# Forget-gate projection reworked: packed hi/lo weights, two token halves, row copies moved to ScalarE, and the tail after the first feed-forward reordered

A Trainium2 kernel in raw Bass, reviewed for correctness before it was run.

## The reference

~~~python
import math
import jax, jax.numpy as jnp
from jax import lax
import numpy as np
D_MODEL = 1024
BATCH = 1
SEQ = 512
DEPTH = 2
HEAD_DIM = 64
N_GROUPS = D_MODEL // HEAD_DIM
N_MEM_HEADS = 4
N_MIX_HEADS = N_GROUPS - N_MEM_HEADS
D_MIX = N_MIX_HEADS * HEAD_DIM
D_MEM = N_MEM_HEADS * HEAD_DIM
CHUNK = 128
Q_BLOCK = 128
N_MEM_TOKENS = 256
D_FF = 4 * D_MODEL
N_A_LAYERS = DEPTH - DEPTH // 2
N_B_LAYERS = DEPTH // 2
DN_ALPHA = (2 * DEPTH) ** 0.25
DN_BETA = (8 * DEPTH) ** -0.25
LN_EPS = 1e-5
kernel_name = "yoco_gmlp_fox_memory_hybrid"
def layer_norm(x, g, b):
    xf = x.astype(jnp.float32)
    mu = jnp.mean(xf, axis=-1, keepdims=True)
    var = jnp.mean(jnp.square(xf - mu), axis=-1, keepdims=True)
    y = (xf - mu) * lax.rsqrt(var + LN_EPS)
    return (y * g.astype(jnp.float32) + b.astype(jnp.float32)).astype(x.dtype)
def chunked_sgu(u, v, w_s, b_s):
    bsz, s, g, dh = v.shape
    n_chunks = s // CHUNK
    causal = jnp.tril(jnp.ones((CHUNK, CHUNK), dtype=bool))
    w = jnp.where(causal[None], w_s, jnp.zeros_like(w_s))
    vc = v.reshape(bsz, n_chunks, CHUNK, g, dh)
    mixed = jnp.einsum('gts,bnsgd->bntgd', w, vc) + b_s.T[None, None, :, :, None]
    return u * mixed.reshape(bsz, s, g, dh)
def fox_attention(q, k, v, logcum):
    bsz, s, h, dh = q.shape
    n_blk = s // Q_BLOCK
    scale = 1.0 / math.sqrt(dh)
    qb = q.reshape(bsz, n_blk, Q_BLOCK, h, dh).transpose(1, 0, 2, 3, 4)
    cb = logcum.reshape(bsz, h, n_blk, Q_BLOCK).transpose(2, 0, 1, 3)
    kpos = jnp.arange(s)
    def one_block(args):
        qi, ci, i = args
        sc = jnp.einsum('bqhd,bkhd->bhqk', qi, k).astype(jnp.float32) * scale
        sc = sc + ci[..., None] - logcum[:, :, None, :]
        qpos = i * Q_BLOCK + jnp.arange(Q_BLOCK)
        mask = kpos[None, :] <= qpos[:, None]
        sc = jnp.where(mask[None, None], sc, -jnp.inf)
        p = jax.nn.softmax(sc, axis=-1)
        return jnp.einsum('bhqk,bkhd->bqhd', p.astype(v.dtype), v)
    out = lax.map(one_block, (qb, cb, jnp.arange(n_blk)))
    return out.transpose(1, 0, 2, 3, 4).reshape(bsz, s, h, dh)
def memory_attention(qm, mk, mv):
    scale = 1.0 / math.sqrt(qm.shape[-1])
    sc = jnp.einsum('bshd,bmhd->bhsm', qm, mk).astype(jnp.float32) * scale
    p = jax.nn.softmax(sc, axis=-1)
    out = jnp.einsum('bhsm,bmhd->bshd', p.astype(mv.dtype), mv)
    return out.reshape(qm.shape[0], qm.shape[1], D_MEM)
def sq_relu_mlp(x, w_up, w_down):
    h = jnp.square(jax.nn.relu(x @ w_up))
    return h @ w_down
def setup_inputs(seed: int = 0) -> dict:
    key = jax.random.key(seed)
    ks = jax.random.split(key, 20)
    f32 = jnp.float32
    d = D_MODEL
    nrm = lambda k, shp: jax.random.normal(k, shp, f32)
    x = nrm(ks[0], (BATCH, SEQ, d))
    mem = nrm(ks[1], (BATCH, N_MEM_TOKENS, d))
    a_w_in = nrm(ks[2], (N_A_LAYERS, d, 2 * D_MIX + D_MEM)) * d ** -0.5
    a_sgu_ln_g = 1.0 + 0.02 * nrm(ks[3], (N_A_LAYERS, D_MIX))
    a_sgu_ln_b = 0.02 * nrm(ks[4], (N_A_LAYERS, D_MIX))
    a_w_s = nrm(ks[5], (N_A_LAYERS, N_MIX_HEADS, CHUNK, CHUNK)) * (0.5 * CHUNK ** -0.5)
    a_b_s = 1.0 + 0.02 * nrm(ks[6], (N_A_LAYERS, N_MIX_HEADS, CHUNK))
    kv_wk = nrm(ks[7], (d, D_MIX)) * d ** -0.5
    kv_wv = nrm(ks[8], (d, D_MIX)) * d ** -0.5 * DN_BETA
    kv_wf = nrm(ks[9], (d, N_MIX_HEADS)) * d ** -0.5
    kv_w = jnp.concatenate([kv_wk, kv_wv, kv_wf], axis=-1)
    kv_b_f = jnp.linspace(1.0, 6.0, N_MIX_HEADS, dtype=f32) + 0.01 * nrm(ks[10], (N_MIX_HEADS,))
    b_w_q = nrm(ks[11], (N_B_LAYERS, d, D_MIX + D_MEM)) * d ** -0.5
    mk = nrm(ks[12], (DEPTH, d, D_MEM)) * d ** -0.5
    mv = nrm(ks[13], (DEPTH, d, D_MEM)) * d ** -0.5 * DN_BETA
    mem_w_kv = jnp.concatenate([mk, mv], axis=-1)
    w_o = nrm(ks[14], (DEPTH, D_MIX + D_MEM, d)) * (D_MIX + D_MEM) ** -0.5 * DN_BETA
    ln_g = 1.0 + 0.02 * nrm(ks[15], (DEPTH, 2, d))
    ln_b = 0.02 * nrm(ks[16], (DEPTH, 2, d))
    w_up = nrm(ks[17], (DEPTH, d, D_FF)) * d ** -0.5
    w_down = nrm(ks[18], (DEPTH, D_FF, d)) * D_FF ** -0.5 * DN_BETA
    return {"x": x, "mem": mem, "a_w_in": a_w_in, "a_sgu_ln_g": a_sgu_ln_g,
            "a_sgu_ln_b": a_sgu_ln_b, "a_w_s": a_w_s, "a_b_s": a_b_s,
            "kv_w": kv_w, "kv_b_f": kv_b_f, "b_w_q": b_w_q, "mem_w_kv": mem_w_kv,
            "w_o": w_o, "ln_g": ln_g, "ln_b": ln_b, "w_up": w_up, "w_down": w_down}
def reference(x, mem, a_w_in, a_sgu_ln_g, a_sgu_ln_b, a_w_s, a_b_s, kv_w, kv_b_f,
              b_w_q, mem_w_kv, w_o, ln_g, ln_b, w_up, w_down):
    bsz, s, _ = x.shape
    m = mem.shape[1]
    k_sh = v_sh = logcum = None
    for layer in range(DEPTH):
        if layer < N_A_LAYERS:
            z = x @ a_w_in[layer]
            zu = jax.nn.gelu(z[..., :D_MIX])
            zv = layer_norm(jax.nn.gelu(z[..., D_MIX:2 * D_MIX]), a_sgu_ln_g[layer], a_sgu_ln_b[layer])
            qm = z[..., 2 * D_MIX:]
            mix = chunked_sgu(zu.reshape(bsz, s, N_MIX_HEADS, HEAD_DIM),
                              zv.reshape(bsz, s, N_MIX_HEADS, HEAD_DIM),
                              a_w_s[layer], a_b_s[layer]).reshape(bsz, s, D_MIX)
        else:
            if layer == N_A_LAYERS:
                kvf = x @ kv_w
                k_sh = kvf[..., :D_MIX].reshape(bsz, s, N_MIX_HEADS, HEAD_DIM)
                v_sh = kvf[..., D_MIX:2 * D_MIX].reshape(bsz, s, N_MIX_HEADS, HEAD_DIM)
                f_logit = kvf[..., 2 * D_MIX:].astype(jnp.float32) + kv_b_f.astype(jnp.float32)
                logcum = jnp.cumsum(jax.nn.log_sigmoid(f_logit), axis=1).transpose(0, 2, 1)
            j = layer - N_A_LAYERS
            z = x @ b_w_q[j]
            q = z[..., :D_MIX].reshape(bsz, s, N_MIX_HEADS, HEAD_DIM)
            qm = z[..., D_MIX:]
            mix = fox_attention(q, k_sh, v_sh, logcum).reshape(bsz, s, D_MIX)
        mkv = mem @ mem_w_kv[layer]
        mk = mkv[..., :D_MEM].reshape(bsz, m, N_MEM_HEADS, HEAD_DIM)
        mv = mkv[..., D_MEM:].reshape(bsz, m, N_MEM_HEADS, HEAD_DIM)
        mo = memory_attention(qm.reshape(bsz, s, N_MEM_HEADS, HEAD_DIM), mk, mv)
        y = jnp.concatenate([mix, mo], axis=-1) @ w_o[layer]
        x = layer_norm(DN_ALPHA * x + y, ln_g[layer, 0], ln_b[layer, 0])
        x = layer_norm(DN_ALPHA * x + sq_relu_mlp(x, w_up[layer], w_down[layer]),
                       ln_g[layer, 1], ln_b[layer, 1])
    return x
_drawn_inputs = setup_inputs
def setup_inputs(seed=0):
    import zlib
    import numpy as np
    out = dict(_drawn_inputs(seed))
    spreads = {}
    factors = {'mem': 4.469, 'a_sgu_ln_g': 28.711, 'a_sgu_ln_b': 29.714, 'a_b_s': 8.0, 'mem_w_kv': 3.627}
    for name, (base, spread) in spreads.items():
        noise = np.random.default_rng([zlib.crc32(name.encode()), seed]).standard_normal(out[name].shape)
        drawn = base * np.exp(spread * noise) if base else spread * noise
        out[name] = __import__('jax').numpy.asarray(drawn.astype(out[name].dtype))
    for name, factor in factors.items():
        out[name] = (out[name] * factor).astype(out[name].dtype)
    return out
~~~

## The kernel before

This version passed the check below.

Parts that the change does not touch are left out, as marked.

~~~python
from contextlib import ExitStack
import concourse.bass as bass
from concourse import mybir
from concourse.alu_op_type import AluOpType as ALU
ACT = mybir.ActivationFunctionType
AX = mybir.AxisListType
F32 = mybir.dt.float32
F32R = mybir.dt.float32r
P = 128
HALF = P // 2
MASKED = -1.0e37
LN_EPS = 1e-5
class Pos:
    def __init__(self, base, trip=None, step=0):
        self.base, self.trip, self.step = base, trip, step
    def at(self, off=0, mul=1):
        n = self.base * mul + off
        return n if self.trip is None else self.trip * (self.step * mul) + n
    def half(self, off=0):
        n = (self.base + off) // 2
        return n if self.trip is None else self.trip * (self.step // 2) + n
    def plus(self, off):
# ... lines 23 to 31 left out
def trunk_kernel(nc, x, mem, a_w_in, a_sgu_ln_g, a_sgu_ln_b, a_w_s, a_b_s, kv_w, kv_b_f, b_w_q,
                 mem_w_kv, w_o, ln_g, ln_b, w_up, w_down, out):
    _, T, D = x.shape
    M = mem.shape[1]
    KT = D // P
    TT = T // P
    MT = M // P
    HEADS = a_w_s.shape[1]
    PAIRS = HEADS // 2
    DMIX = HEADS * HALF
    MEMPAIRS = (D - DMIX) // P
    FF = w_up.shape[2]
    FT = FF // P // 2
    SCALE = float(HALF) ** -0.5
    ALPHA = float(2 * w_up.shape[0]) ** 0.25
    assert (T, D, M, HEADS, FF) == (512, 1024, 256, 12, 4096) and a_w_s.shape[2] == P
    B_MEM = [[0, 1, 2, 3], [26, 27, 92, 93]]
    G_MEM = [[0, 1, 2, 3], [30, 31, 82, 83]]
    B_AV = G_AV = 4
    B_AQ = G_AQ = 10
    B_AU = G_AU = 12
    B_WO, G_WO = [18, 114], [18, 104]
    B_UP = [[28, 60], [122, 154]]
    G_UP = [[32, 56], [116, 140]]
    B_DN = [[44, 76], [138, 170]]
    G_DN = [[48, 72], [132, 156]]
    B_BQ, G_BQ = 94, 84
    B_FOX, G_FOX = 96, 86
    WHOLE = [4, 6, 4]
    G_LN = [G_WO[0], G_DN[0][1], G_WO[1]]
    SPLIT_UNITS = [24, 25, 90, 91, 120, 121]
    AHEAD_UNITS = [28, 29, 94, None, 124, 125]
    EARLY_UNITS = [26, 27, 28, 29, 30, 31, 92, 93, 94, 122, 123, 124, 125]
    PART0, SQ0, ADD0 = [0, 4, 6], [0, 12, 22], [0, 9, 16]
    HT = T // 2
    STEP_A, STEP_B, STEP_FOX, STEP_LAST = 0, 2, 3, 8
    T_MEM, T_MV, T_AV, T_PAR, T_WS = [0, 31], [4, 35], 5, 11, 12
    T_STEP = [15, 20]
    LATE = 4
    H_MEM, H_MV, H_WS = [0, 24], [4, 28], 5
    H_STEP = [8, 13]
    Q_MEM, Q_AQ, Q_BQ = [0, 4], 2, 6
    ctx = ExitStack()
    with ctx:
        def psum(name):
            return ctx.enter_context(nc.psum_tensor(name, [P, 512], F32))
        def sem(name):
            return ctx.enter_context(nc.semaphore(name))
        base = [(nc.sbuf_base + 63) // 64 * 64]
        def put(name, shape, dtype, offset=None):
            size = 4
            for n in shape[1:]:
# ... lines 84 to 102 left out
        ones_r = put("ones_r", [P, P], F32R)
        ones_f = put("ones_f", [P, P], F32)
        causal = put("causal", [P, T], F32)
        head_rows = put("head_rows", [P, PAIRS], F32)
        eps = put("eps", [P, 1], F32)
        par_raw = put("par_raw", [64, P], F32)
        par = put("par", [P, 64], F32)
        neg_max = put("neg_max", [P, 16], F32)
        row_sum = put("row_sum", [P, 16], F32)
        inv_sum = put("inv_sum", [P, 16], F32)
        sgu_stats = put("sgu_stats", [P, TT, PAIRS // 2, 6], F32)
        sgu_mv = put("sgu_mv", [P, TT, 2], F32)
        sgu_root = put("sgu_root", [P, TT], F32)
        sgu_rstd = put("sgu_rstd", [P, TT], F32)
        wf_raw = put("wf_raw", [P, KT, HEADS], F32)
        wf_hi = put("wf_hi", [P, KT, HEADS], F32R)
        wf_lo = put("wf_lo", [P, KT, HEADS], F32R)
        bf_row = put("bf_row", [P, HEADS], F32)
        v_tmp = put("v_tmp", [P, 2, T], F32)
        probs = put("probs", [P, 2, T], F32)
        top = base[0] + (128 - base[0]) % 512
        mix_hi = put("mix_hi", [P, KT, T], F32R, top)
        mix_lo = put("mix_lo", [P, KT, T], F32R, top + 16 * K1)
        qm = put("qm", [P, 2 * MEMPAIRS, T], F32R, top + 32 * K1)
        A0 = top + 40 * K1
        u_t = put("u_t", [P, PAIRS, T], F32, A0)
        z_nat = put("z_nat", [P, TT, DMIX], F32, A0 + 12 * K1)
        pa_hi = put("pa_hi", [P, 2, MT, T], F32R, A0 + 24 * K1)
        pa_lo = put("pa_lo", [P, 2, MT, T], F32R, A0 + 32 * K1)
        z_hi = put("z_hi", [P, 2, TT, P], F32R, A0 + 40 * K1)
        gate_even = put("gate_even", [P, 2, 2 * P], F32, A0 + 44 * K1)
        ws_hi = put("ws_hi", [P, HEADS, P], F32R, A0 + 46 * K1)
# ... lines 135 to 265 left out
        def space(b):
# ... lines 267 to 270 left out
            return b.at(-1)
        def tokens(h):
            return slice(h * HT, (h + 1) * HT)
        def part_g(n, h, j):
# ... lines 275 to 385 left out
        def _(pe):
            def products(target, terms, start=True, stop=True):
                for n, (lhs, rhs) in enumerate(terms):
                    last = pe.matmul(target, lhs, rhs, start=start and n == 0,
# ... lines 390 to 394 left out
            def project(b, g, hi, lo, columns=T, order=range(KT), ready=None, parts=(0, KT),
# ... lines 396 to 407 left out
                if parts[1] == KT:
                    last.then_inc(w_used, 1)
            def project_part(b, g, hi, lo, h, order=range(KT), parts=(0, KT), start=True, stop=True):
                own = tokens(h)
                for n in range(*parts):
# ... lines 413 to 439 left out
            def memory_projection(layer, c, parts=(0, KT)):
# ... lines 441 to 443 left out
                project(Pos(B_MEM[layer][c]), Pos(G_MEM[layer][c]), mem_hi[layer], mem_lo[layer], M, parts=parts,
                        ready=ready if c == 0 else None)
            def memory_values(layer):
                for c in range(2, 4):
                    g = Pos(G_MEM[layer][c])
                    pe.wait_ge(proj_free[g.slot], g.half(2))
                transposes(Pos(T_MV[layer]), [v_tmp[:, c, m * P:(m + 1) * P] for m in range(MT) for c in range(2)])
            def scores(s, u):
# ... lines 452 to 468 left out
                elif double(s):
                    if u == 0:
                        for q in range(MEMPAIRS):
                            pe.wait_ge(proj_free[q], (G_BQ + q) // 2 + 1)
                    for own in (2 * head, 2 * head + 1):
                        last = products(bank[:, own % 2 * M:(own % 2 + 1) * M],
# ... lines 475 to 541 left out
                        scores(s, u)
                    if u >= 2:
                        turn(s, u - 2)
                    if not ahead(s):
                        scores(s, u)
                attend(s, 0)
                turn(s, 6)
                filler(8)
                turn(s, 7)
                if s.base == STEP_B:
                    cumulate()
                filler(9)
                attend(s, 1)
                if values is not None:
                    turn_values(s, values)
            def project_two(b, g, n, between=None):
                blocks = (b, g), (b.plus(1), g.plus(1))
                def high(c, k, h):
                    (u, q), own = blocks[c], tokens(h)
                    wh, wl = weights(u)
                    if k == 0 and h == 0:
                        pe.wait_ge(w_split, u.at(1))
                        wait(pe, proj_free[q.slot], q.half())
                    pe.wait_ge(x_hi_ready, KT * (2 * n + 1 + h) + k + 1)
                    products(proj[q.slot][:, own], [(wh[:, k], x_hi[:, k, own]), (wl[:, k], x_hi[:, k, own])], k == 0, False)
                def low(c, k, h):
                    (u, q), own = blocks[c], tokens(h)
                    pe.wait_ge(x_ready, KT * (2 * n + 1 + h) + k + 1)
                    last = products(proj[q.slot][:, own], [(weights(u)[0][:, k], x_lo[:, k, own])], False, k == KT - 1)
                    if k == KT - 1 and h:
                        last.then_inc(w_used, 1)
                for c in range(2):
                    for k in range(KT):
                        high(c, k, 0)
                        if between and (c, k) in between:
                            between[c, k]()
                    for k in range(KT if not between else 0):
                        low(c, k, 0)
                for c in range(2 if between else 0):
                    for k in range(KT):
                        low(c, k, 0)
                for k in range(KT + 2):
                    if k < KT:
                        high(0, k, 1)
                        high(1, k, 1)
                    if k >= 2:
                        low(0, k - 2, 1)
                        if k >= 3:
                            low(1, k - 3, 1)
                low(1, KT - 1, 1)
            out_order = [6, 7, 0, 1, 2, 3, 4, 5]
            def out_start(layer, c, n):
                def ready(n):
                    if layer:
                        pe.wait_ge(mix_ready, 2 * STEP_B + n + 1 if n < 2 else 2 * (STEP_FOX + n - 2) + 2)
                    elif n < 2:
                        pe.wait_ge(mix_ready, 2 * n + 2)
# ... lines 599 to 626 left out
            def shift_sum(n):
                pe.wait_ge(shift_ready, n + 1)
                products(sc[0][:, :], [(ones_r[:, :], shift_in[:, :])]).then_inc(shift_done, 1)
            def layer_sums(n, h, early):
                g = part_g(n, h, KT - 1)
# ... lines 632 to 687 left out
            def feed_forward(layer):
                for half in range(2):
# ... lines 690 to 712 left out
                    def down(b, g, ready=False):
                        for c in range(2):
                            project(b.plus(c), g, h_hi[:, c * KT:(c + 1) * KT], h_lo[:, c * KT:(c + 1) * KT],
                                    ready=(lambda n: pe.wait_ge(h_ready, h0 + c * KT + n + 1)) if ready else None,
                                    start=c == 0, stop=c == 1)
                    if half and layer:
# ... lines 719 to 747 left out
                for j in range(PAIRS):
                    both = slice(2 * j, 2 * j + 2)
                    for c in range(2):
                        wait(pe, sgu_gated, 2 * (j - 1) + c + 1)
                        twice = bs_rows[0:64, both].rearrange("p (a h) t -> p a (h t)", a=1).broadcast_to([64, 2, 2 * P])
                        products(sc[c][:, :].rearrange("p (a x) -> p a x", a=2), [(ones_r[0:64, :], twice)], stop=False)
                        pe.wait_ge(z_ready, j + 1)
                        for n in range(2):
                            own = sc[c][:, n * 2 * P:(n + 1) * 2 * P]
                            zh, zl = z_hi[:, j % 2, 2 * c + n], z_lo[:, j % 2, 2 * c + n]
                            last = products(own, [(zh, ws_hi[:, both]), (zh, ws_lo[:, both]), (zl, ws_hi[:, both])], start=False, stop=n == 1)
                        last.then_inc(sgu_done, 1)
                    out_start(0, 0, j)
                    if j >= 2:
                        out_start(0, 1, j - 2)
            def forget_gate():
                pe.wait_ge(wf_ready, 1)
                terms = []
                for k in range(KT):
                    terms += [(wf_hi[:, k], x_hi[:, k]), (wf_hi[:, k], x_lo[:, k]), (wf_lo[:, k], x_hi[:, k])]
                products(pv[1][0:HEADS, :], terms).then_inc(f_done, 1)
            def turn_forget_gate():
                pe.wait_ge(f_out, 1)
                for t in range(TT):
                    last = pe.transpose(pv[1][:, t * HEADS:(t + 1) * HEADS], f_turned[0:HEADS, t * P:(t + 1) * P],
                                        ident[0:HEADS, 0:HEADS])
                last.then_inc(f_done, 1)
            def cumulate():
                pe.wait_ge(f_act, 3)
                pe.wait_ge(f_step, 5)
                pe.wait_ge(tri_set, 2)
                pe.wait_ge(exp_done, 8 * STEP_B + 7)
                for t in range(TT):
                    span = tri_r[:, 0:T - t * P]
                    last = products(sc[0][:, t * P:T], [(lf_hi[:, t], span), (lf_lo[:, t], span)],
                                    t == 0, t == TT - 1)
                last.then_inc(cum_done, 1)
            pe.wait_ge(const_ready, 4)
            for n in range(4):
                memory_transposes(0, n)
            for c in range(4):
# ... lines 789 to 793 left out
            def turn_v(t, g):
                pe.wait_ge(proj_free[g.slot], g.half(2))
                transposes(t, [v_tmp[:, g.slot, t * P:(t + 1) * P] for t in range(TT)])
            project(Pos(B_AV), Pos(G_AV), x_hi, x_lo, ready=lambda k: pe.wait_ge(x_ready, k + 1))
            memory_values(0)
            with pe.Fori(0, PAIRS // 2 - 1) as i:
# ... lines 800 to 815 left out
            for c, n in ((0, 6), (1, 4), (0, 7), (1, 5), (1, 6), (1, 7)):
                out_start(0, c, n)
            out_projection(0)
            def memory_pair(first, n):
                memory_projection(1, first, (0, 2))
                layer_sums(n, 1, True)
                memory_projection(1, first, (2, 5))
                layer_sums(n, 1, False)
                memory_projection(1, first, (5, KT))
                memory_projection(1, first + 1, (0, 1))
                layer_spread(n, 1)
                memory_projection(1, first + 1, (1, KT))
            memory_pair(0, 0)
            feed_forward(0)
            memory_pair(2, 1)
            project_two(Pos(B_BQ), Pos(G_BQ), 1)
            forget_gate()
            memory_values(1)
            turn_forget_gate()
            pe.wait_ge(lf_ones, 2)
            pair_step(Pos(STEP_B), Pos(B_FOX), Pos(G_FOX), values=Pos(0))
            with pe.Fori(0, 2) as i:
                for j in range(2):
                    pair_step(Pos(STEP_FOX + j, i, 2), Pos(B_FOX + 3 * (j + 1), i, 6),
                              Pos(G_FOX + 3 * (j + 1), i, 6), values=Pos(j + 1, i, 2))
            pair_step(Pos(7), Pos(B_FOX + 15), Pos(G_FOX + 15), values=Pos(5))
            pair_step(Pos(STEP_LAST), extra={0: [(0, 0)], 1: [(0, 1)], 2: [(0, 2)], 3: [(0, 3)], 4: [(1, 0)], 5: [(0, 4)], 6: [(1, 1)],
                                             7: [(1, 2)], 8: [(0, 5), (1, 3)], 9: [(0, 6), (1, 4)]})
            for c, n in ((1, 5), (1, 6), (0, 7), (1, 7)):
                out_start(1, c, n)
            out_projection(1)
            feed_forward(1)
        @block.scalar
        def _(act):
            def prepare(b):
# ... lines 851 to 853 left out
                wait(act, w_used, space(b))
                act.copy(weights(b)[0], w_raw[:, b.slot]).then_inc(w_hi_ready, 1)
            def prepare_row(k):
                b = Pos(B_DN[1][1] + k)
# ... lines 858 to 860 left out
                elif k >= FT - LATE // 2:
                    act.wait_ge(w_used, B_DN[1][1] + k - 1 - LATE // 2)
                act.copy(down_parts(k)[0], w_raw[:, b.slot].rearrange("p k n -> p (k n)")).then_inc(w_hi_ready, 1)
            def turned_hi(t, target, source=None):
                act.wait_ge(tr_done, t.at(1))
                act.copy(target, tr[t.slot][:, :] if source is None else source).then_inc(tr_hi, 1)
            def halves(b, g, own, other=None, scale=1.0):
                act.wait_ge(w_used, b.at(1))
# ... lines 869 to 873 left out
                last.then_inc(qk_hi, 1)
            def plain(b, g, target, function=ACT.Copy):
                act.wait_ge(w_used, b.at(1))
                act.activation(target, proj[g.slot][:, 0:target.shape[-1]], function).then_inc(proj_free[g.slot], 1)
            def memory_hi(layer, n):
                turned_hi(Pos(T_MEM[layer] + n), mem_hi[layer][:, 2 * n:2 * n + 2],
                          mem_bank[layer][n][:, :].rearrange("p (k m) -> p k m", k=2))
            def memory_projection(layer, c):
# ... lines 882 to 885 left out
                else:
                    plain(b, g, v_tmp[:, c - 2, 0:M])
            def memory_queries(b, g, c):
                halves(b, g, [qm[own_rows(head), 2 * c + head, :] for head in range(2)], scale=SCALE)
            def memory_values(layer):
                turned_hi(Pos(T_MV[layer]), mv_hi[:, :, :], tr[T_MV[layer] % 2][:, :].rearrange("p (m c) -> p m c", m=MT))
            def exponentials(s, u):
# ... lines 893 to 929 left out
            def pair_step(s, b=None, g=None, values=None, late=None):
# ... lines 931 to 955 left out
                if double(s):
                    act.wait_ge(cum_done, 1)
                    act.copy(cum[:, :], sc[0][:, :]).then_inc(f_act, 1)
                if b is not None:
                    step_projection(s, b.plus(2), g.plus(2), 2)
                attended(s, 1)
                if values is not None:
                    act.wait_ge(vt_done, values.at(1))
                    act.copy(v_hi[:, values.slot], values_bank(s)[:, :].rearrange("p (t c) -> p t c", t=TT)).then_inc(vt_hi, 1)
            def squares(n, j, g):
                if j.base < 2:
# ... lines 967 to 976 left out
            def shift_source(n, g):
                act.wait_ge(proj_free[g % 2], g // 2 + 1)
                act.copy(shift_in[:, :], x32[:, 0]).then_inc(shift_ready, 1)
            def root(n, h):
                own = slice(2 * h, 2 * h + 2)
                act.wait_ge(ln_step, 5 * (2 * n + h) + 3)
                act.activation(ln_sqrt[:, own], ln_var[:, own], ACT.Sqrt, bias=eps[:, 0:1]).then_inc(ln_root, 1)
            def finish(n, h, tiles):
                own, m = tokens(h), 2 * n + h
                for k in tiles:
                    act.wait_ge(fin_moved, KT * m + k + 1)
                    gain = dict(bias=par[:, 32 + KT * n + k:33 + KT * n + k], scale=par[:, KT * n + k:KT * n + k + 1])
                    if k == 0:
                        act.activation(x_hi[:, k, own], x32[:, k, own], ACT.Identity, **gain).then_inc(x_hi_ready, 1)
                        act.wait_ge(x_hi_ready, KT * (m + 1) + k + 1)
                        act.activation(x32[:, k, own], x32[:, k, own], ACT.Identity, **gain).then_inc(fin_ready, 1)
                    else:
                        act.activation(x32[:, k, own], x32[:, k, own], ACT.Identity, **gain).then_inc(fin_ready, 1)
                        act.wait_ge(fin_ready, KT * m + k + 1)
                        act.copy(x_hi[:, k, own], x32[:, k, own]).then_inc(x_hi_ready, 1)
            def feed_forward(layer):
                for half in range(2):
# ... lines 999 to 1095 left out
            def trunk_hi(tiles):
                for k in tiles:
                    act.wait_ge(x_out, k + 1)
                    act.copy(x_hi[:, k], x32[:, k]).then_inc(x_hi_ready, 1)
            prepare(Pos(1))
            memory_projection(0, 0)
# ... lines 1102 to 1116 left out
            for row in (0, 32):
                act.dma_start(bs_raw[row:row + 1, :, :], a_b_s).then_inc(sgu_landed, 16)
            act.dma_start(wf_raw[:, :, :], kv_w[:, 2 * DMIX:].rearrange("(k p) n -> p k n", p=P)).then_inc(wf_landed, 16)
            act.dma_start(bf_row[:, :], kv_b_f.rearrange("(a n) -> a n", a=1).broadcast_to([P, HEADS])).then_inc(wf_landed, 16)
            gate_input(Pos(0))
            act.dma_start(g_all[:, :], a_sgu_ln_g.broadcast_to([P, DMIX])).then_inc(sgu_landed, 16)
# ... lines 1123 to 1127 left out
            act.wait_ge(sgu_landed, 64)
            act.copy(bs_rows[0:64, :, :], bs_raw[0:64, :, :]).then_inc(bs_hi, 1)
            prepare(Pos(B_AV + PAIRS))
            gate_input(Pos(PAIRS - 1))
# ... lines 1132 to 1143 left out
            for j in range(2):
                act.copy(z_hi[:, j % 2], z_nat[:, :, j * P:(j + 1) * P]).then_inc(z_hi_ready, 1)
            pair_step(Pos(STEP_A + 1), Pos(B_AU + 3), Pos(G_AU + 3))
            for j in range(PAIRS + 1):
# ... lines 1148 to 1154 left out
                if 0 < j < PAIRS - 1:
                    act.wait_ge(sgu_done, 2 * j)
                    act.copy(z_hi[:, (j + 1) % 2], z_nat[:, :, (j + 1) * P:(j + 2) * P]).then_inc(z_hi_ready, 1)
                for c in range(2):
                    if j:
                        act.wait_ge(sgu_gated, 2 * (j - 1) + c + 1)
                        act.copy(mix_hi[:, j - 1, c * 2 * P:(c + 1) * 2 * P], gated(j - 1, c)).then_inc(sgu_hi, 1)
            act.wait_ge(sgu_ready, 2 * PAIRS)
            act.dma_start(mem2_nat[:, :, :], mem[0].rearrange("(m p) d -> p m d", p=P)).then_inc(mem2_landed, 16)
            out_projection(0)
            prepare(Pos(28))
            memory_projection(1, 0)
            prepare(Pos(29))
            memory_projection(1, 1)
            prepare(Pos(30))
            finish(0, 1, range(KT))
            prepare(Pos(31))
            feed_forward(0)
            for c in range(MEMPAIRS):
                if c:
                    prepare(Pos(B_BQ + c + 1))
                memory_queries(Pos(B_BQ + c), Pos(G_BQ + c), c)
            memory_values(1)
            act.wait_ge(tri_set, 1)
            act.copy(tri_r[:, :], tri_f[:, :]).then_inc(tri_set, 1)
            act.wait_ge(f_step, 2)
            act.activation(f_exp[:, :, :], f_abs[:, :, :], ACT.Exp).then_inc(f_act, 1)
            act.wait_ge(f_act, 1)
            act.activation(f_ln[:, :, :], f_exp[:, :, :], ACT.Ln, bias=1.0).then_inc(f_act, 1)
            act.wait_ge(f_step, 4)
            act.wait_ge(lf_zeroed, 2)
            for r in range(0, P, 32):
                last = act.copy(lf_hi[:, :, r:r + HEADS], f_sp[:, :, :])
            last.then_inc(f_act, 1)
            pair_step(Pos(STEP_B), Pos(B_FOX), Pos(G_FOX), values=Pos(0))
            with act.Fori(0, 2) as i:
                for j in range(2):
                    pair_step(Pos(STEP_FOX + j, i, 2), Pos(B_FOX + 3 * (j + 1), i, 6),
                              Pos(G_FOX + 3 * (j + 1), i, 6), values=Pos(j + 1, i, 2))
            pair_step(Pos(7), Pos(B_FOX + 15), Pos(G_FOX + 15), values=Pos(5))
            pair_step(Pos(STEP_LAST), late=Pos(B_WO[1] + 1))
            out_projection(1)
            act.dma_start(g_out[:, :], ln_g[1, 1:2, :].broadcast_to([P, D])).then_inc(out_landed, 16)
            act.dma_start(b_out[:, :], ln_b[1, 1:2, :].broadcast_to([P, D])).then_inc(out_landed, 16)
            prepare(Pos(B_UP[1][0] + 2))
# ... lines 1200 to 1208 left out
        def _(dve):
            def rest(target, whole, hi):
                return dve.tensor_tensor(target, whole, hi.bitcast(F32), ALU.subtract)
            def prepare(b):
# ... lines 1213 to 1217 left out
            def prepare_row(k):
# ... lines 1219 to 1221 left out
                rest(lo, w_raw[:, b.slot].rearrange("p k n -> p (k n)"), hi).then_inc(w_split, 1)
            def turned_lo(t, h, target, hi, source=None):
                dve.wait_ge(tr_hi, h.at(1))
                rest(target, tr[t.slot][:, :] if source is None else source, hi).then_inc(tr_free, 1)
            def halves(g, q, targets, his, scale=1.0):
                dve.wait_ge(qk_hi, q.at(1))
# ... lines 1228 to 1239 left out
            def memory_keys(layer, c):
                halves(Pos(G_MEM[layer][c]), Pos(Q_MEM[layer] + c),
                       [mk_rest[own_rows(head), 2 * c + head, :] for head in range(2)],
                       [mk_twice[own_rows(head), 2 * c + head, :] for head in range(2)])
            def memory_queries(g, q, c):
                halves(g, q, [qm[other_rows(head), 2 * c + head, :] for head in range(2)],
                       [qm[own_rows(head), 2 * c + head, :] for head in range(2)], SCALE)
            def memory_values(layer):
                turned_lo(Pos(T_MV[layer]), Pos(H_MV[layer]), mv_lo[:, :, :], mv_hi[:, :, :],
                          tr[T_MV[layer] % 2][:, :].rearrange("p (m c) -> p m c", m=MT))
            def row_max(s, u):
                dve.wait_ge(sc_done, s.at(u + 1, 8))
                if double(s):
                    dve.tensor_reduce(neg_max[:, 2 * u:2 * u + 2], sc[u % 2][:, :].rearrange("p (h m) -> p h m", h=2), AX.X, ALU.max,
                                      negate=True).then_inc(max_done, 1)
                    return
                n = keys(s, u) * P
# ... lines 1257 to 1261 left out
                dve.tensor_reduce(neg_max[:, u:u + 1], sc[u % 2][:, 0:n], AX.X, ALU.max,
                                  negate=True).then_inc(max_done, 1)
            def normalize(s, u):
                own = probs[:, u % 2, 0:keys(s, u) * P]
# ... lines 1266 to 1304 left out
            def gate_scale(n):
# ... lines 1306 to 1308 left out
                dve.scalar_tensor_tensor(out=z_nat[:, n], in0=z_nat[:, n], scalar=sgu_mv[:, n, 0:1], in1=g_all[:, :],
                                         op0=ALU.subtract, op1=ALU.mult).then_inc(zn_ready, 1)
            def gate_root():
                dve.wait_ge(bn_root, 1)
                dve.reciprocal(sgu_rstd[:, :], sgu_root[:, :]).then_inc(bn_step, 1)
            def gate_norm(n):
                dve.wait_ge(bn_step, TT + 1)
                dve.wait_ge(zn_ready, n + 1)
                dve.scalar_tensor_tensor(out=z_nat[:, n], in0=z_nat[:, n], scalar=sgu_rstd[:, n:n + 1], in1=b_all[:, :],
                                         op0=ALU.mult, op1=ALU.add).then_inc(zg_ready, 1)
            def fox_query(pair, g, head):
                j, rows = pair.slot, own_rows(head)
# ... lines 1321 to 1435 left out
            def finish(n, h, between={}):
                m, own = 2 * n + h, tokens(h)
                def move(k):
                    dve.wait_ge(spread_done, 2 * m + 2)
                    dve.wait_ge(fin_scaled, KT * m + k + 1)
                    dve.tensor_tensor(x32[:, k, own], x32[:, k, own], stat[h][1][:, 0:HT], ALU.subtract).then_inc(fin_moved, 1)
                dve.wait_ge(spread_done, 2 * m + 1)
                for k in range(KT):
# ... lines 1444 to 1610 left out
                    last.then_inc(sgu_gated, 1)
                if 0 < j < PAIRS - 1:
                    gate_lo(j + 1)
                for c in range(2):
                    if j:
                        cols = slice(c * 2 * P, (c + 1) * 2 * P)
                        dve.wait_ge(sgu_hi, 2 * (j - 1) + c + 1)
                        rest(mix_lo[:, j - 1, cols], gated(j - 1, c), mix_hi[:, j - 1, cols]).then_inc(sgu_ready, 1)
            out_projection(0)
            prepare(Pos(28))
            memory_keys(1, 0)
            prepare(Pos(29))
            finish(0, 1, {1: (lambda: memory_keys(1, 1),), 5: (lambda: prepare(Pos(30)),)})
            prepare(Pos(31))
            feed_forward(0)
            for c in range(MEMPAIRS):
                if c:
                    prepare(Pos(B_BQ + c + 1))
                memory_queries(Pos(G_BQ + c), Pos(Q_BQ + c), c)
            dve.wait_ge(f_done, 1)
            dve.tensor_copy(f_turned[0:HEADS, :], pv[1][0:HEADS, :]).then_inc(f_out, 1)
            memory_values(1)
            dve.wait_ge(f_done, 2)
            dve.tensor_tensor(f_log[:, :, :], pv[1][:, 0:TT * HEADS].rearrange("p (t h) -> p t h", t=TT),
                              bf_row[:, :].rearrange("p (a h) -> p a h", a=1).broadcast_to([P, TT, HEADS]), ALU.add).then_inc(f_step, 1)
            dve.wait_ge(f_step, 1)
            dve.scalar_tensor_tensor(out=f_abs[:, :, :], in0=f_log[:, :, :], scalar=-1.0, in1=f_log[:, :, :],
                                     op0=ALU.mult, op1=ALU.min).then_inc(f_step, 1)
            dve.tensor_scalar(f_neg[:, :, :], f_log[:, :, :], -1.0, 0.0, ALU.mult, ALU.max).then_inc(f_step, 1)
            dve.wait_ge(f_step, 3)
            dve.wait_ge(f_act, 2)
            dve.tensor_tensor(f_sp[:, :, :], f_ln[:, :, :], f_neg[:, :, :], ALU.add).then_inc(f_step, 1)
            dve.wait_ge(f_step, 4)
            dve.wait_ge(lf_zeroed, 2)
            dve.wait_ge(f_act, 3)
            for r in range(0, P, 32):
                last = rest(lf_lo[:, :, r:r + HEADS], f_sp[:, :, :], lf_hi[:, :, r:r + HEADS])
            last.then_inc(f_step, 1)
            pair_step(Pos(STEP_B), Pos(B_FOX), Pos(G_FOX), values=Pos(0))
            for j in range(4):
                pair_step(Pos(STEP_FOX + j), Pos(B_FOX + 3 * (j + 1)), Pos(G_FOX + 3 * (j + 1)), values=Pos(j + 1))
            pair_step(Pos(7), Pos(B_FOX + 15), Pos(G_FOX + 15), values=Pos(5))
            pair_step(Pos(STEP_LAST), late=Pos(B_WO[1] + 1))
            out_projection(1)
            finish(2, 1, {2: (lambda: prepare(Pos(B_UP[1][0] + 2)),)})
# ... lines 1656 to 1658 left out
            for t in range(TT):
# ... lines 1660 to 1666 left out
                for c, part in enumerate(halves_of):
                    dve.scalar_tensor_tensor(out=y_nat[:, t, part], in0=rows_of[t][c][:, :], scalar=y_mv[:, t, 0:1],
                                             in1=g_out[:, part], op0=ALU.subtract, op1=ALU.mult).then_inc(y_centred, 1)
                dve.wait_ge(y_rooted, t + 1)
                dve.reciprocal(y_rstd[:, t:t + 1], y_root[:, t:t + 1]).then_inc(y_step, 1)
                dve.wait_ge(y_step, 2 * t + 2)
                for c, part in enumerate(halves_of):
                    dve.wait_ge(y_centred, 2 * t + c + 1)
                    dve.scalar_tensor_tensor(out=y_nat[:, t, part], in0=y_nat[:, t, part], scalar=y_rstd[:, t:t + 1],
                                             in1=b_out[:, part], op0=ALU.mult, op1=ALU.add).then_inc(y_done, 1)
        @block.gpsimd
        def _(pool):
            steps = [0]
            def behind(instruction):
                steps[0] += 1
                instruction.then_inc(pool_step, 1)
                pool.wait_ge(pool_step, steps[0])
            def trunk_lo(m, k, own=slice(0, T)):
                pool.wait_ge(x_hi_ready, KT * m + k + 1)
                if m:
                    pool.wait_ge(fin_ready, KT * (m - 1) + k + 1)
                pool.tensor_tensor(x_lo[:, k, own], x32[:, k, own], x_hi[:, k, own].bitcast(F32), ALU.subtract).then_inc(x_ready, 1)
            pool.memset(eps[:, :], LN_EPS)
            behind(pool.memset(ident[:, :], 0.0))
# ... lines 1691 to 1695 left out
            for head in range(2):
                pool.wait_ge(const_ready, 2 + head)
                pool.memset(mk_rest[other_rows(head), head:2 * MEMPAIRS:2, :].bitcast(F32), 0.0).then_inc(const_ready, 1)
            for k in range(KT):
                trunk_lo(0, k)
            pool.memset(bs_raw[0:64, :, :], 0.0).then_inc(bs_cleared, 1)
            pool.wait_ge(ws_landed, 16)
            pool.affine_select(out=ws_raw[:, :, :], in_=ws_raw[:, :, :], compare_op=ALU.is_ge, fill=0.0, base=0,
                               pattern=[[0, HEADS], [-1, P]], channel_multiplier=1).then_inc(ws_masked, 1)
            behind(pool.memset(head_rows[:, :], 0.0))
            for n, row in enumerate((64, 96, 1, 33)):
                last = pool.affine_select(out=head_rows[:, :], in_=head_rows[:, :], compare_op=ALU.not_equal, fill=1.0,
                                          base=-row, pattern=[[-2, PAIRS]], channel_multiplier=1)
                if n < 3:
                    behind(last)
            last.then_inc(const_ready, 1)
            pool.wait_ge(wf_landed, 32)
            pool.tensor_copy(wf_hi[:, :, :], wf_raw[:, :, :]).then_inc(wf_hi_ready, 1)
            pool.wait_ge(wf_hi_ready, 1)
            pool.tensor_tensor(wf_lo[:, :, :], wf_raw[:, :, :], wf_hi[:, :, :].bitcast(F32), ALU.subtract).then_inc(wf_ready, 1)
            def tile_there(n, j, g):
                if j.base < 2 and j.trip is None:
                    pool.wait_ge(shifted, 2 * n + j.base + 1)
                else:
                    pool.wait_ge(proj_free[g.slot], g.half(2))
            def add_tile(n, j, g):
                first = j.base == 1
                tile_there(n, j, g)
                for source, adds, sums, other in ((x32_tile(j), sum_added, total, x32[:, 0]),
                                                  (square[:, j.slot, :], sq_added, total_sq, square[:, 0])):
                    if sums is total_sq:
                        pool.wait_ge(sq_ready, j.at(SQ0[n] + 1))
                    if not first:
                        pool.wait_ge(adds, j.at(ADD0[n] - 1))
                    pool.tensor_tensor(sums[:, :], other if first else sums[:, :], source, ALU.add).then_inc(adds, 1)
            def add_part(n, j, h):
                g, own = part_g(n, h, j), tokens(h)
                pool.wait_ge(proj_free[g.slot], g.half(2))
                for source, adds, sums in ((x32[:, j, own], sum_added, total), (square[:, j % 2, own], sq_added, total_sq)):
                    if sums is total_sq:
                        pool.wait_ge(sq_ready, squared(n, j, h))
                    pool.wait_ge(adds, added(n, j, h) - 1)
                    pool.tensor_tensor(sums[:, own], sums[:, own], source, ALU.add).then_inc(adds, 1)
            def layer_norm(n):
                g = G_LN[n]
# ... lines 1741 to 1780 left out
_INS = ["x", "mem", "a_w_in", "a_sgu_ln_g", "a_sgu_ln_b", "a_w_s", "a_b_s", "kv_w", "kv_b_f", "b_w_q",
        "mem_w_kv", "w_o", "ln_g", "ln_b", "w_up", "w_down"]
def kernel(**inputs):
# ... lines 1784 to 1788 left out
    for name in _INS:
        a = np.ascontiguousarray(inputs[name])
        arrays[f"in_{name}"] = a
        args.append(nc.dram_tensor(f"in_{name}", a.shape, mybir.dt.from_np(a.dtype), kind="ExternalInput").ap())
    out = nc.dram_tensor("out_y", inputs["x"].shape, F32, kind="ExternalOutput").ap()
# ... lines 1794 to 1797 left out
~~~

## The change

The change shortens the serial stretch between the layer-1 query projection and the first attention step. High and low forget-gate weights share one 24-column stationary operand, so one pass over `x_hi` yields both products. A stacked identity, `two_ident`, then adds the two row groups during the turn to token-major layout. The gate is computed per token half, the first half inside `project_two` through `halfway`. ScalarE evacuates each half while VectorE and ScalarE interleave the memory queries and values with the log-sigmoid chain.

~~~diff
--- before.py
+++ after.py
@@ -114,10 +114,10 @@
         sgu_mv = put("sgu_mv", [P, TT, 2], F32)
         sgu_root = put("sgu_root", [P, TT], F32)
         sgu_rstd = put("sgu_rstd", [P, TT], F32)
         wf_raw = put("wf_raw", [P, KT, HEADS], F32)
-        wf_hi = put("wf_hi", [P, KT, HEADS], F32R)
-        wf_lo = put("wf_lo", [P, KT, HEADS], F32R)
+        wf_both = put("wf_both", [P, KT, 2 * HEADS], F32R)
+        two_ident = put("two_ident", [P, HEADS], F32)
         bf_row = put("bf_row", [P, HEADS], F32)
         v_tmp = put("v_tmp", [P, 2, T], F32)
         probs = put("probs", [P, 2, T], F32)
         top = base[0] + (128 - base[0]) % 512
@@ -553,9 +553,9 @@
                 filler(9)
                 attend(s, 1)
                 if values is not None:
                     turn_values(s, values)
-            def project_two(b, g, n, between=None):
+            def project_two(b, g, n, between=None, halfway=None):
                 blocks = (b, g), (b.plus(1), g.plus(1))
                 def high(c, k, h):
                     (u, q), own = blocks[c], tokens(h)
                     wh, wl = weights(u)
@@ -579,8 +579,10 @@
                         low(c, k, 0)
                 for c in range(2 if between else 0):
                     for k in range(KT):
                         low(c, k, 0)
+                if halfway:
+                    halfway()
                 for k in range(KT + 2):
                     if k < KT:
                         high(0, k, 1)
                         high(1, k, 1)
@@ -759,19 +761,23 @@
                         last.then_inc(sgu_done, 1)
                     out_start(0, 0, j)
                     if j >= 2:
                         out_start(0, 1, j - 2)
-            def forget_gate():
+            def forget_gate(h):
                 pe.wait_ge(wf_ready, 1)
-                terms = []
+                own = tokens(h)
                 for k in range(KT):
-                    terms += [(wf_hi[:, k], x_hi[:, k]), (wf_hi[:, k], x_lo[:, k]), (wf_lo[:, k], x_hi[:, k])]
-                products(pv[1][0:HEADS, :], terms).then_inc(f_done, 1)
+                    both = (pv[1][0:2 * HEADS, own], wf_both[:, k], x_hi[:, k, own])
+                    high = (pv[1][0:HEADS, own], wf_both[:, k, 0:HEADS], x_lo[:, k, own])
+                    for target, lhs, rhs in (both, high) if k < KT - 1 else (high, both):
+                        last = pe.matmul(target, lhs, rhs, start=k == 0 and lhs.shape[-1] == 2 * HEADS,
+                                         stop=k == KT - 1 and lhs.shape[-1] == 2 * HEADS, skip_group_check=True)
+                last.then_inc(f_done, 1)
             def turn_forget_gate():
-                pe.wait_ge(f_out, 1)
+                pe.wait_ge(f_out, 2)
                 for t in range(TT):
-                    last = pe.transpose(pv[1][:, t * HEADS:(t + 1) * HEADS], f_turned[0:HEADS, t * P:(t + 1) * P],
-                                        ident[0:HEADS, 0:HEADS])
+                    last = pe.matmul(pv[1][:, t * HEADS:(t + 1) * HEADS], f_turned[0:2 * HEADS, t * P:(t + 1) * P],
+                                     two_ident[0:2 * HEADS, :], start=True, stop=True)
                 last.then_inc(f_done, 1)
             def cumulate():
                 pe.wait_ge(f_act, 3)
                 pe.wait_ge(f_step, 5)
@@ -827,10 +833,10 @@
                 memory_projection(1, first + 1, (1, KT))
             memory_pair(0, 0)
             feed_forward(0)
             memory_pair(2, 1)
-            project_two(Pos(B_BQ), Pos(G_BQ), 1)
-            forget_gate()
+            project_two(Pos(B_BQ), Pos(G_BQ), 1, halfway=lambda: forget_gate(0))
+            forget_gate(1)
             memory_values(1)
             turn_forget_gate()
             pe.wait_ge(lf_ones, 2)
             pair_step(Pos(STEP_B), Pos(B_FOX), Pos(G_FOX), values=Pos(0))
@@ -1169,19 +1175,24 @@
             prepare(Pos(30))
             finish(0, 1, range(KT))
             prepare(Pos(31))
             feed_forward(0)
-            for c in range(MEMPAIRS):
-                if c:
-                    prepare(Pos(B_BQ + c + 1))
-                memory_queries(Pos(B_BQ + c), Pos(G_BQ + c), c)
-            memory_values(1)
+            def gate_rows(h):
+                own = slice(h * T // 2, (h + 1) * T // 2)
+                act.wait_ge(f_done, h + 1)
+                act.copy(f_turned[0:2 * HEADS, own], pv[1][0:2 * HEADS, own]).then_inc(f_out, 1)
             act.wait_ge(tri_set, 1)
             act.copy(tri_r[:, :], tri_f[:, :]).then_inc(tri_set, 1)
+            gate_rows(0)
+            prepare(Pos(B_BQ + 2))
+            memory_queries(Pos(B_BQ), Pos(G_BQ), 0)
+            gate_rows(1)
+            memory_queries(Pos(B_BQ + 1), Pos(G_BQ + 1), 1)
             act.wait_ge(f_step, 2)
             act.activation(f_exp[:, :, :], f_abs[:, :, :], ACT.Exp).then_inc(f_act, 1)
             act.wait_ge(f_act, 1)
             act.activation(f_ln[:, :, :], f_exp[:, :, :], ACT.Ln, bias=1.0).then_inc(f_act, 1)
+            memory_values(1)
             act.wait_ge(f_step, 4)
             act.wait_ge(lf_zeroed, 2)
             for r in range(0, P, 32):
                 last = act.copy(lf_hi[:, :, r:r + HEADS], f_sp[:, :, :])
@@ -1622,22 +1633,19 @@
             prepare(Pos(29))
             finish(0, 1, {1: (lambda: memory_keys(1, 1),), 5: (lambda: prepare(Pos(30)),)})
             prepare(Pos(31))
             feed_forward(0)
-            for c in range(MEMPAIRS):
-                if c:
-                    prepare(Pos(B_BQ + c + 1))
-                memory_queries(Pos(G_BQ + c), Pos(Q_BQ + c), c)
-            dve.wait_ge(f_done, 1)
-            dve.tensor_copy(f_turned[0:HEADS, :], pv[1][0:HEADS, :]).then_inc(f_out, 1)
-            memory_values(1)
-            dve.wait_ge(f_done, 2)
+            prepare(Pos(B_BQ + 2))
+            memory_queries(Pos(G_BQ), Pos(Q_BQ), 0)
+            dve.wait_ge(f_done, 3)
             dve.tensor_tensor(f_log[:, :, :], pv[1][:, 0:TT * HEADS].rearrange("p (t h) -> p t h", t=TT),
                               bf_row[:, :].rearrange("p (a h) -> p a h", a=1).broadcast_to([P, TT, HEADS]), ALU.add).then_inc(f_step, 1)
             dve.wait_ge(f_step, 1)
             dve.scalar_tensor_tensor(out=f_abs[:, :, :], in0=f_log[:, :, :], scalar=-1.0, in1=f_log[:, :, :],
                                      op0=ALU.mult, op1=ALU.min).then_inc(f_step, 1)
             dve.tensor_scalar(f_neg[:, :, :], f_log[:, :, :], -1.0, 0.0, ALU.mult, ALU.max).then_inc(f_step, 1)
+            memory_queries(Pos(G_BQ + 1), Pos(Q_BQ + 1), 1)
+            memory_values(1)
             dve.wait_ge(f_step, 3)
             dve.wait_ge(f_act, 2)
             dve.tensor_tensor(f_sp[:, :, :], f_ln[:, :, :], f_neg[:, :, :], ALU.add).then_inc(f_step, 1)
             dve.wait_ge(f_step, 4)
@@ -1709,11 +1717,13 @@
                 if n < 3:
                     behind(last)
             last.then_inc(const_ready, 1)
             pool.wait_ge(wf_landed, 32)
-            pool.tensor_copy(wf_hi[:, :, :], wf_raw[:, :, :]).then_inc(wf_hi_ready, 1)
-            pool.wait_ge(wf_hi_ready, 1)
-            pool.tensor_tensor(wf_lo[:, :, :], wf_raw[:, :, :], wf_hi[:, :, :].bitcast(F32), ALU.subtract).then_inc(wf_ready, 1)
+            wf_hi, wf_lo = wf_both[:, :, 0:HEADS], wf_both[:, :, HEADS:2 * HEADS]
+            pool.tensor_tensor(two_ident[:, :], ident[:, 0:HEADS], ident[:, HEADS:2 * HEADS], ALU.add).then_inc(wf_hi_ready, 1)
+            pool.tensor_copy(wf_hi, wf_raw[:, :, :]).then_inc(wf_hi_ready, 1)
+            pool.wait_ge(wf_hi_ready, 2)
+            pool.tensor_tensor(wf_lo, wf_raw[:, :, :], wf_hi.bitcast(F32), ALU.subtract).then_inc(wf_ready, 1)
             def tile_there(n, j, g):
                 if j.base < 2 and j.trip is None:
                     pool.wait_ge(shifted, 2 * n + j.base + 1)
                 else:
~~~

## The check

The check is the build for the chip, then a run in the instruction-level simulator with its race detector on. The run must end, and the outputs must be finite and agree with the reference within bounds. The ways it can end:

A. it passes
B. a data race: two accesses to the same memory (SBUF, PSUM or DRAM) that nothing orders, a PSUM bank conflict among them
C. a semaphore race: a wait that different increments can meet, or an increment or clear that is not ordered with a wait and can change what the wait sees
D. deadlock or hang: instructions wait on each other for ever, whether the build finds the cycle, the simulator stops, or the run times out
E. NaN or inf turns up in an output or on the way
F. wrong values: finite, but they differ from the reference by more than the check allows
G. a read of memory that was never written or still holds another tile's data, or an access out of bounds
H. the build refuses the kernel: no space, an operand or instruction that the hardware rules do not allow, or a check of the builder such as low-precision accumulation
I. the chip stops the program with an error

## The review, before the run

**1. Bank `pv[1]` between the two halves (least trusted).**
- `forget_gate(0)` writes `pv[1][0:24, 0:256]` and raises `f_done` to 1. ScalarE's `gate_rows(0)` waits `f_done >= 1` and reads those columns.
- PE meanwhile runs the second half of `project_two`, then `forget_gate(1)`, which writes `pv[1][0:24, 256:512]`. That is the same 2 KiB bank and the same partition quadrant.
- The only wait in `forget_gate` is `pe.wait_ge(wf_ready, 1)`. The second half of `project_two` waits for `x_hi_ready` and `x_ready` up to KT*4+8 = 40. ScalarE's part of those comes from `finish`, ahead of `gate_rows(0)` in its stream.
- The `w_split` and `proj_free` waits apply only at `k == 0 and h == 0`. The first wait on `f_out` is in `turn_forget_gate`, after both halves. So nothing orders PE's second-half writes after ScalarE's first-half read.
- The columns are disjoint, so values would survive in a plain memory model. The Trainium skill, "PSUM — Partial Sum Buffer", says two engines must be kept apart by bank and quadrant, not by address.
- In `finish` the kernel keeps halves in separate banks: `stat[h][1][:, 0:HT]`.
- Time gives little margin. After the last `x_hi` copy, ScalarE still has the `tri_set` wait and a 512-column copy before `gate_rows(0)`. PE has only a few 256-column products left before `forget_gate(1)`.
- The old code wrote the whole bank once and raised `f_done` once before any reader, so it had no such overlap.

**2. `pv[1]` taken earlier.** `forget_gate(0)` now runs before PE waits for second-half tokens, so `finish(1, 1)` may still be reading `stat[1]`. The old position came after every `x_ready` of that half. The `stat` bank assignment is not shown. If `stat[1]` includes `pv[1]`, this is a second unordered overwrite.

**3. Aliased SBUF.** `tri_r` and `f_turned` are written earlier than before, and their placement is not shown. PE program order before `f_done` covers feed-forward reads for `f_turned`. `layer_spread(1, 1)` precedes `finish(1, 1)` and so covers them for `tri_r`. It does not cover the tail of the last memory projection. The old `f_turned[0:HEADS, :]` slices suggest more than 12 partitions were declared.

**4. Counts, found safe.**
- `f_done` gets 1, 2 and 3 from the two halves and the turn. Waits are `h + 1` on ScalarE and 3 on VectorE.
- `f_out` gets two increments and PE waits for 2 before overwriting `pv[1]`.
- `wf_hi_ready` gets two increments, waited at 2. `two_ident` is therefore ordered before `wf_ready` and PE's use.
- `ident` is covered if its increment is among the first two of `const_ready`, which Pool has already waited for.

**5. Deadlock.**
- `prepare(Pos(B_BQ + 2))` appears to need block 94 used, the same condition as `memory_queries(0)`.
- ScalarE reaches `gate_rows(1)` without needing VectorE's `f_step`. VectorE's `memory_values(1)` waits for ScalarE's, which needs only `f_step >= 2` and PE transposes. There is no cycle.
- The moved `tri_set` wait is safe unless Pool's hidden code waits for a later ScalarE step.

**6. Accumulation and numerics, safe.**
- `both` starts at k = 0 and stops at k = 7, where the order flips to `(high, both)`.
- Rows 0–11 collect whi·xhi + whi·xlo and rows 12–23 collect wlo·xhi.
- `two_ident` has ones at p = c and p = 12 + c, so the turn adds them: [24,128]ᵀ × [24,12] gives [128,12].
- The start in half 1 clears written bits across the bank but leaves the finished data of half 0.

**7. Space and operands.** `wf_both` equals the two old tensors at 768 bytes and `two_ident` adds 48. `top` could move by 512 bytes, which is a small risk. Strided slices and `bitcast` match patterns already in use.

Chances: A 0.29, B 0.57, C 0.02, D 0.03, E 0.01, F 0.03, G 0.02, H 0.03, I 0.00.

Forecast: B.

## The result

The version failed with a data race.

~~~text
PsumBankConflict: PSUM bank conflict (core 0): PE WRITE(pv1) and the earlier DVE READ(pv1) both use PSUM bank 7, partitions 0-31, and nothing orders them: the earlier instruction is DVE instruction #462 and engine PE is only synchronized with DVE instructions through #458. Two engines may not access one 2048-byte PSUM bank within the same 32-partition quadrant at the same time, reads included and whether or not their bytes overlap (here partitions 0-127 on DVE and 0-23 on PE): the bank is one single-ported RAM per partition and the hardware does not arbitrate. On trn2 the NEFF runs to completion and NRT reports TRAINIUM_NC_ERROR_TYPE_PSUM_COLLISION (NRT_EXEC_COMPLETED_WITH_ERR, code 1004), a colliding read can return corrupted data and a colliding Activation or DVE write is mostly dropped; measured for every pairing of a PE write, an Activation read or write and a DVE read or write in one block, clean across quadrants and across banks. Order the two with a semaphore wait, or put them on different banks. (neuron-cc's scheduler fences such pairs, in a pass concourse does not run; Tile serializes the accesses to each PSUM bank.)
Prior Instruction I-8287 : DVE TensorTensor wait:S[fin_scaled]>=28 out=[dt.float32@x32_53_set+1792:[[4096, 128], [1, 256]]] in=[dt.float32@x32_53_set+1792:[[4096, 128], [1, 256]], dt.float32@pv1_set:[[512, 128], [1, 256]]] op=AluOpType.subtract  update:S[fin_moved]++1
Current Instruction I-3097 :  PE Matmult wait:S[wf_ready]>=1 out=[dt.float32@pv1_set:[[512, 24], [1, 256]]] in=[dt.float32r@x_hi_49_set:[[4096, 128], [1, 256]], dt.float32r@wf_both_75_set:[[192, 128], [1, 24]]] start_tensor_calc=True stop_tensor_calc=False tile_size=(128, 32) tile_position=(0, 0) 
~~~

## The repair

A later version passed the same check. Against the failing version:

~~~diff
--- before.py
+++ after.py
@@ -758,30 +758,32 @@
                             own = sc[c][:, n * 2 * P:(n + 1) * 2 * P]
                             zh, zl = z_hi[:, j % 2, 2 * c + n], z_lo[:, j % 2, 2 * c + n]
                             last = products(own, [(zh, ws_hi[:, both]), (zh, ws_lo[:, both]), (zl, ws_hi[:, both])], start=False, stop=n == 1)
                         last.then_inc(sgu_done, 1)
                     out_start(0, 0, j)
                     if j >= 2:
                         out_start(0, 1, j - 2)
             def forget_gate(h):
                 pe.wait_ge(wf_ready, 1)
+                if h:
+                    pe.wait_ge(f_out, 1)
                 own = tokens(h)
                 for k in range(KT):
-                    both = (pv[1][0:2 * HEADS, own], wf_both[:, k], x_hi[:, k, own])
-                    high = (pv[1][0:HEADS, own], wf_both[:, k, 0:HEADS], x_lo[:, k, own])
+                    both = (tr[0][0:2 * HEADS, own], wf_both[:, k], x_hi[:, k, own])
+                    high = (tr[0][0:HEADS, own], wf_both[:, k, 0:HEADS], x_lo[:, k, own])
                     for target, lhs, rhs in (both, high) if k < KT - 1 else (high, both):
                         last = pe.matmul(target, lhs, rhs, start=k == 0 and lhs.shape[-1] == 2 * HEADS,
                                          stop=k == KT - 1 and lhs.shape[-1] == 2 * HEADS, skip_group_check=True)
                 last.then_inc(f_done, 1)
             def turn_forget_gate():
                 pe.wait_ge(f_out, 2)
                 for t in range(TT):
-                    last = pe.matmul(pv[1][:, t * HEADS:(t + 1) * HEADS], f_turned[0:2 * HEADS, t * P:(t + 1) * P],
+                    last = pe.matmul(tr[0][:, t * HEADS:(t + 1) * HEADS], f_turned[0:2 * HEADS, t * P:(t + 1) * P],
                                      two_ident[0:2 * HEADS, :], start=True, stop=True)
                 last.then_inc(f_done, 1)
             def cumulate():
                 pe.wait_ge(f_act, 3)
                 pe.wait_ge(f_step, 5)
                 pe.wait_ge(tri_set, 2)
                 pe.wait_ge(exp_done, 8 * STEP_B + 7)
                 for t in range(TT):
                     span = tri_r[:, 0:T - t * P]
@@ -1173,19 +1175,19 @@
             prepare(Pos(29))
             memory_projection(1, 1)
             prepare(Pos(30))
             finish(0, 1, range(KT))
             prepare(Pos(31))
             feed_forward(0)
             def gate_rows(h):
                 own = slice(h * T // 2, (h + 1) * T // 2)
                 act.wait_ge(f_done, h + 1)
-                act.copy(f_turned[0:2 * HEADS, own], pv[1][0:2 * HEADS, own]).then_inc(f_out, 1)
+                act.copy(f_turned[0:2 * HEADS, own], tr[0][0:2 * HEADS, own]).then_inc(f_out, 1)
             act.wait_ge(tri_set, 1)
             act.copy(tri_r[:, :], tri_f[:, :]).then_inc(tri_set, 1)
             gate_rows(0)
             prepare(Pos(B_BQ + 2))
             memory_queries(Pos(B_BQ), Pos(G_BQ), 0)
             gate_rows(1)
             memory_queries(Pos(B_BQ + 1), Pos(G_BQ + 1), 1)
             act.wait_ge(f_step, 2)
             act.activation(f_exp[:, :, :], f_abs[:, :, :], ACT.Exp).then_inc(f_act, 1)
@@ -1631,19 +1633,19 @@
             prepare(Pos(28))
             memory_keys(1, 0)
             prepare(Pos(29))
             finish(0, 1, {1: (lambda: memory_keys(1, 1),), 5: (lambda: prepare(Pos(30)),)})
             prepare(Pos(31))
             feed_forward(0)
             prepare(Pos(B_BQ + 2))
             memory_queries(Pos(G_BQ), Pos(Q_BQ), 0)
             dve.wait_ge(f_done, 3)
-            dve.tensor_tensor(f_log[:, :, :], pv[1][:, 0:TT * HEADS].rearrange("p (t h) -> p t h", t=TT),
+            dve.tensor_tensor(f_log[:, :, :], tr[0][:, 0:TT * HEADS].rearrange("p (t h) -> p t h", t=TT),
                               bf_row[:, :].rearrange("p (a h) -> p a h", a=1).broadcast_to([P, TT, HEADS]), ALU.add).then_inc(f_step, 1)
             dve.wait_ge(f_step, 1)
             dve.scalar_tensor_tensor(out=f_abs[:, :, :], in0=f_log[:, :, :], scalar=-1.0, in1=f_log[:, :, :],
                                      op0=ALU.mult, op1=ALU.min).then_inc(f_step, 1)
             dve.tensor_scalar(f_neg[:, :, :], f_log[:, :, :], -1.0, 0.0, ALU.mult, ALU.max).then_inc(f_step, 1)
             memory_queries(Pos(G_BQ + 1), Pos(Q_BQ + 1), 1)
             memory_values(1)
             dve.wait_ge(f_step, 3)
             dve.wait_ge(f_act, 2)
~~~

## Which parts matter

Each of these was run through the same check:

- the repair without its part at lines 1640 to 1640 (from `dve.tensor_tensor(f_log[:, :, :], pv[1][:, 0:TT * HEADS].rearrange("p `) of the failing version: passed the check
- only the part of the repair at lines 767 to 770 (from `own = tokens(h)`) of the failing version: gave wrong values ("output 0 (1, 512, 1024): relative error 4.498e-02 (under 2e-2 is asked for); farthest at (0, 297, 120): -0.5351345539093018 for -0.19221270084381104")
- the repair without its part at lines 778 to 778 (from `last = pe.matmul(pv[1][:, t * HEADS:(t + 1) * HEADS], f_turned[0:2 * H`) of the failing version: gave wrong values ("output 0 (1, 512, 1024): relative error 4.100e-02 (under 2e-2 is asked for); farthest at (0, 189, 658): 1.485580563545227 for 1.7207757234573364")
- the repair without its part at lines 1182 to 1182 (from `act.copy(f_turned[0:2 * HEADS, own], pv[1][0:2 * HEADS, own]).then_inc`) of the failing version: gave wrong values ("output 0 (1, 512, 1024): relative error 4.498e-02 (under 2e-2 is asked for); farthest at (0, 297, 120): -0.5351345539093018 for -0.19221270084381104")
- only the part of the repair at lines 778 to 778 (from `last = pe.matmul(pv[1][:, t * HEADS:(t + 1) * HEADS], f_turned[0:2 * H`) of the failing version: failed with a data race, as before
- only the part of the repair at lines 1182 to 1182 (from `act.copy(f_turned[0:2 * HEADS, own], pv[1][0:2 * HEADS, own]).then_inc`) of the failing version: failed with a data race, as before

## Why

**The fault.** `project_two(Pos(B_BQ), Pos(G_BQ), 1, halfway=lambda: forget_gate(0))` places the first half of the gate between the two token halves. `forget_gate(0)` writes `pv[1][0:2 * HEADS, own]`, and its only wait is `pe.wait_ge(wf_ready, 1)`. At that moment VectorE may still be reading `pv[1]` in `finish(1, 1)`.

**Decoding the message.** The DVE instruction waits for `fin_scaled>=28`. In `finish`, that is `KT * m + k + 1` = 8·3 + 3 + 1, so m = 3 (n = 1, h = 1) and k = 3. The x32 offset agrees: 1792 = 3·512 + 256, which is tile 3 of the second half. It is `move(3)`, whose operand `stat[h][1][:, 0:HT]` is printed as `pv1_set` with 256 columns from offset 0. The PE instruction writes 24 partitions and the same 256 columns of `pv1_set`, with `wf_both` as the weights and a start flag. That is the first product of `forget_gate(0)`. The bytes overlap on partitions 0–23; more than the bank is shared.

**Why the old position was safe.** PE's first half waits for `x_hi_ready` and `x_ready` up to 8·(2·1+1+0) + 8 = 32, which covers `finish(1, 0)`. Its second half waits up to 40. ScalarE raises `x_hi_ready` to 33–40 only after `act.wait_ge(fin_moved, KT * m + k + 1)` with m = 3, that is, after VectorE's moves. The old gate stood after all of this and inherited the order. The new call stands before it, so PE is ordered with VectorE only through #458.

**What the repair does.** Moving the targets of `both` and `high` to `tr[0]` removes the conflict: `forget_gate(0)` no longer touches the bank being read. This cures the fault. The part at 767 to 770 alone ended the race report. The parts at 778 and at 1182 alone left it.

The part at 767 to 770 alone gave wrong values (4.498e-02), because `gate_rows` still copied from `pv[1]`. The repair without 1182 gave the identical error at the same element. Without 778 the turn wrote `pv[1]` while VectorE read `tr[0]`, and the error was 4.100e-02. These two lines do not cure the race; for the values to be right, 1182 must follow the move and 778 must write the bank that 1640 reads.

The repair without 1640 passed. By the code, `f_log` then takes whatever an earlier phase left in `pv[1]`, while the turned gate sits unread in `tr[0]`. The pass shows that the output bound does not see this, not that the line is idle. Why the error stays under 2e-2 is not shown.

**The added wait.** `if h: pe.wait_ge(f_out, 1)` orders `forget_gate(1)` after ScalarE's `gate_rows(0)`, which reads the other columns of the same bank and quadrant. No other wait in the code shown orders that pair. It is a different pair from the reported one, and no run isolates the wait; its place suggests that it belongs to the part at 767 to 770.

**Not settled.** What DVE #458 is, and whether `move(4)` to `move(7)` read after PE's write. Leaving `pv[1]` in place with a wait on `fin_moved` reaching 32 before `forget_gate(0)`, plus the `f_out` wait, should also order the accesses, at the cost of the early start (not run).

## On a chip

Yes, if the two overlap in time. The Trainium skill, "PSUM — Partial Sum Buffer", measures a TensorE write against a VectorE read of one bank and quadrant as a collision error (status 1004), mostly with wrong data for the reader. Here the columns coincide as well, so by the code a later `move` could subtract gate products in place of the mean term even without a collision.

## The review in hindsight

The letter was right, and section 2 named the pair that the tool reported: "`forget_gate(0)` now runs before PE waits for second-half tokens, so `finish(1, 1)` may still be reading `stat[1]`." The deciding step was comparing the old position, after every `x_ready` of that half, with the new one. The review left one condition open, whether `stat[1]` includes `pv[1]`; the lines that settle it are left out.

The reported pair was not the one that the review ranked riskiest. The review gave least trust to ScalarE's `gate_rows(0)` against `forget_gate(1)`. That pair comes later in PE's stream, has disjoint columns, and was not what the tool stopped on. The code shown supports the suspicion, and the repair adds `pe.wait_ge(f_out, 1)` for it, but no run reports or isolates it.

Section 2 could have carried the numbers: first-half waits for `x_hi_ready` and `x_ready` end at 32, VectorE's moves in `finish(1, 1)` are covered in full only by 33 to 40, and `stat[h][1][:, 0:HT]` covers the same columns 0 to 255 that `tokens(0)` gives the gate.

## What to carry to other kernels

When a PSUM writer is moved earlier in its engine's stream, find the wait that used to place it after the bank's previous readers and check with counter values that it still comes first. An order inherited from program position can disappear without any wait being deleted.

When a result is moved to another bank, move every writer and reader together and check them by reading. One run above passed with a reader left on the old bank, so an output bound can miss such a line.
